# A change to a kernel

A Trainium2 kernel in Tile. Each change is traced through the code before it is run; then its result is given, and at the end why.

## The inputs

From the reference program:

~~~python
D_MODEL = 1024
BATCH = 1
SEQ = 512
DEPTH = 2
DEC_BATCH = 1
DEC_SEQ = 32
PAST_LEN = 512
CHUNK = 64
N_EVEN = (DEPTH + 1) // 2
N_ODD = DEPTH // 2
MIX_WIDTH = D_MODEL
SB_WIDTH = MIX_WIDTH // 2
SB_HEAD_DIM = 64
N_SB_HEADS = SB_WIDTH // SB_HEAD_DIM
SB_SCALE = SB_HEAD_DIM ** -0.5
Q_BLOCK = 128
D_RNN = MIX_WIDTH // 2
N_LRU_BLOCKS = 8
LRU_BLOCK = D_RNN // N_LRU_BLOCKS
CONV_W = 4
LRU_C = 8.0
IN_WIDTH = 3 * SB_WIDTH + 2 * D_RNN
POOL_WINDOWS = (2, 4, 8, 16)
N_POOL_GROUPS = len(POOL_WINDOWS)
POOL_GROUP = D_MODEL // N_POOL_GROUPS
POOL_BUF = max(POOL_WINDOWS) - 1
D_FF = -(-8 * D_MODEL // (3 * 256)) * 256
EPS = 1e-6
kernel_name = "stickbreak_rglru_pool_streaming_step"
_drawn_inputs = setup_inputs
def setup_inputs(seed: int = 0) -> dict:
    key = jax.random.key(seed)
    ks = jax.random.split(key, 32)
    def nrm(k, shape, scale=1.0):
        return jax.random.normal(k, shape, jnp.float32) * scale
    a0 = jax.random.uniform(ks[14], (N_EVEN, D_RNN), jnp.float32, minval=0.9, maxval=0.999) ** (1.0 / LRU_C)
    return {
        "x_prompt": nrm(ks[0], (BATCH, SEQ, D_MODEL)),
        "x_sample": nrm(ks[1], (DEC_BATCH, DEC_SEQ, D_MODEL)),
        "cache_sb_k": nrm(ks[2], (N_EVEN, DEC_BATCH, PAST_LEN, N_SB_HEADS, SB_HEAD_DIM)),
        "cache_sb_v": nrm(ks[3], (N_EVEN, DEC_BATCH, PAST_LEN, N_SB_HEADS, SB_HEAD_DIM)),
        "state_lru_h": nrm(ks[4], (N_EVEN, DEC_BATCH, D_RNN), 0.5),
        "state_lru_conv": nrm(ks[5], (N_EVEN, DEC_BATCH, CONV_W - 1, D_RNN)),
        "state_pool": nrm(ks[6], (N_ODD, DEC_BATCH, POOL_BUF, D_MODEL)),
        "hyb_w_in": nrm(ks[7], (N_EVEN, D_MODEL, IN_WIDTH), D_MODEL ** -0.5),
        "hyb_conv_w": nrm(ks[8], (N_EVEN, CONV_W, D_RNN), CONV_W ** -0.5),
        "hyb_conv_b": nrm(ks[9], (N_EVEN, D_RNN), 0.01),
        "hyb_rg_w": nrm(ks[10], (N_EVEN, N_LRU_BLOCKS, LRU_BLOCK, LRU_BLOCK), LRU_BLOCK ** -0.5),
        "hyb_rg_b": nrm(ks[11], (N_EVEN, D_RNN), 0.01),
        "hyb_ig_w": nrm(ks[12], (N_EVEN, N_LRU_BLOCKS, LRU_BLOCK, LRU_BLOCK), LRU_BLOCK ** -0.5),
        "hyb_ig_b": nrm(ks[13], (N_EVEN, D_RNN), 0.01),
        "hyb_lambda": jnp.log(a0) - jnp.log1p(-a0),
        "hyb_w_out": nrm(ks[15], (N_EVEN, MIX_WIDTH, D_MODEL), MIX_WIDTH ** -0.5),
        "pool_w": nrm(ks[16], (N_ODD, N_POOL_GROUPS, POOL_GROUP, POOL_GROUP), POOL_GROUP ** -0.5),
        "pool_scale": 1.0 + nrm(ks[17], (N_ODD, D_MODEL), 0.1),
        "norm_mix": 1.0 + nrm(ks[18], (DEPTH, D_MODEL), 0.1),
        "norm_ffn": 1.0 + nrm(ks[19], (DEPTH, D_MODEL), 0.1),
        "ffn_gate": nrm(ks[20], (DEPTH, D_MODEL, D_FF), D_MODEL ** -0.5),
        "ffn_up": nrm(ks[21], (DEPTH, D_MODEL, D_FF), D_MODEL ** -0.5),
        "ffn_down": nrm(ks[22], (DEPTH, D_FF, D_MODEL), D_FF ** -0.5),
        "norm_final": 1.0 + nrm(ks[23], (D_MODEL,), 0.1),
    }
def setup_inputs(seed=0):
    import zlib
    import numpy as np
    out = dict(_drawn_inputs(seed))
    spreads = {}
    factors = {'hyb_rg_b': 8.0, 'hyb_ig_b': 8.0}
    for name, (base, spread) in spreads.items():
        noise = np.random.default_rng([zlib.crc32(name.encode()), seed]).standard_normal(out[name].shape)
        drawn = base * np.exp(spread * noise) if base else spread * noise
        out[name] = __import__('jax').numpy.asarray(drawn.astype(out[name].dtype))
    for name, factor in factors.items():
        out[name] = (out[name] * factor).astype(out[name].dtype)
    return out
~~~

## The kernel

This version passes the check below. Parts that the changes do not touch are left out, as marked.

~~~python
import math
from contextlib import ExitStack
import concourse.bass as bass
import concourse.tile as tile
from concourse import mybir
from concourse.masks import make_identity
from concourse._compat import with_exitstack
F32 = mybir.dt.float32
F32R = mybir.dt.float32r
AF = mybir.ActivationFunctionType
ALU = mybir.AluOpType
P = 128
NS, NP = 32, 512
T = NS + NP
HN = T // 2
HALVES = ((0, slice(0, HN)), (1, slice(HN, T)))
LAST = (slice(0, NS + 256), slice(NS + 256, T))
# ... lines 18 to 26 left out
def kernel_body(
    ctx: ExitStack,
    tc: tile.TileContext,
    x_prompt, x_sample, cache_k, cache_v, st_h, st_conv, st_pool,
    w_in, conv_w, conv_b, rg_w, rg_b, ig_w, ig_b, lam, w_out,
    pool_w, pool_scale, norm_mix, norm_ffn, ffn_gate, ffn_up, ffn_down, norm_final,
    y_p, y_s, k_p, v_p, h_p, c_p, pl_p, k_s, v_s, h_s, c_s, pl_s,
):
    nc = tc.nc
    ve, ac, gp, pe = nc.vector, nc.scalar, nc.gpsimd, nc.tensor
# ... lines 37 to 44 stand in the diff
    lg, lp = opened("lp", "left")
    sl = ctx.enter_context(tc.tile_pool(name="sl", bufs=1, side="right"))
    hg, hp = opened("hp", "right")
    wg, wp = opened("wp", "right", 3)
    uid = [0]
    def nm(s):
        uid[0] += 1
        return f"{s}_{uid[0]}"
    def accp():
        return pacc.tile([P, 2, 512], F32, tag="acc", name=nm("acc"))
    def small(t="sm"):
        return psm.tile([P, 512], F32, tag=t, name=nm(t))
# ... lines 57 to 66 left out
    def phase(table):
        ins = ac.preload_act_table_set(table).ins
# ... lines 69 to 71 left out
    def act(*a, **k):
        i = ac.activation(*a, **k).ins
        for p in phases[0]:
            tc.add_manual_dep(i, p.name, nosync, reason="table")
        phases[1].append(i)
    W0 = w_in[0]
    xin = []
    for t in range(4):
        xt = scr(("sA", "sA", "sA", "sB", "sB")[t])
        nc.sync.dma_start(xt, x_prompt[0, P * t : P * (t + 1), :])
        xin.append(xt)
# ... lines 83 to 85 left out
    ac.dma_start(gvec, norm_mix[0].rearrange("(k p) -> k p", p=P))
# ... lines 87 to 110 left out
    for j in range(4):
        gp.affine_select(m01[32 * j : 32 * j + 32], m01[32 * j : 32 * j + 32], pattern=[[-1, NS]],
                         compare_op=ALU.is_gt, fill=0.0, base=0, channel_multiplier=1)
    mone = cst.tile([P, NS], F32, name="mone")
    gp.tensor_scalar(mone, m01, -1.0, 1.0, op0=ALU.mult, op1=ALU.add)
    cols0 = cst.tile([P, KD], F32, name="cols0")
    pc = small()
    pe.transpose(pc[:, :KD], gvec, ident[:KD, :KD])
    ve.tensor_copy(cols0, pc[:, :KD])
    cols = cst.tile([P, 96], F32, name="cols")
    col = lambda i: cols[:, i : i + 1] if i >= KD else cols0[:, i : i + 1]
    def load_w(src, nk):
        raw = wp.tile([P, 8, P], F32, tag="raw", name=nm("raw"))
        nc.sync.dma_start(raw[:, :nk], src.rearrange("(k p) m -> p k m", p=P))
        hi = wp.tile([P, 8, P], F32R, tag="whi", name=nm("whi"))
        ac.activation(hi[:, :nk], raw[:, :nk], AF.Copy)
        lo = wp.tile([P, 8, P], F32R, tag="wlo", name=nm("wlo"))
        ve.tensor_tensor(lo[:, :nk], raw[:, :nk], hi[:, :nk].bitcast(F32), op=ALU.subtract)
        return hi, lo
    def mm3(ps, w, wi, xh, xl, first, last, parts):
        wh, wl = w
        seq = [(wh, xh), (wh, xl), (wl, xh)]
        for j, (a, b) in enumerate(seq):
            for h, s in parts:
                pe.matmul(ps[:, h, : s.stop - s.start], lhsT=a[:, wi, :], rhs=b[:, s],
                          start=first and j == 0, stop=last and j == 2)
    def gemm_steps(ps, src, xh, xl, order=None, parts=HALVES):
        n = src.shape[0] // P
        step = 8 if n == 8 else n // 2
        w = [None]
        def one(pos, j, i):
            if j == 0:
                w[0] = load_w(src[pos * P : (pos + step) * P, :], step)
            mm3(ps, w[0], i, xh[pos + i], xl[pos + i], pos + j == 0, pos + j == n - 1, parts)
        return [lambda a=(pos, j, i): one(*a)
                for pos in range(0, n, step) for j, i in enumerate(order or range(step))]
# ... lines 147 to 149 left out
    x = big.tile([P, KD, T], F32, name="x")
    def finish_rs(ss, parts):
        rt = s2.tile([P, 8], F32, tag="rt", name=nm("rt"), bufs=1)
# ... lines 153 to 156 left out
    def spread(r, rt, ts):
        pb = small(), small()
        for t, s in enumerate(ts):
            n = s.stop - s.start
            o = pb[0][:, P * t : P * t + n] if t < 4 else pb[1][:, :n]
            pe.transpose(o, rt[:n, t : t + 1].to_broadcast([n, P]), ident[:n, :n])
        ac.activation(r[:, ts[0].start : ts[3].stop], pb[0], AF.Copy)
        ac.activation(r[:, ts[4]], pb[1][:, : ts[4].stop - ts[4].start], AF.Copy)
    class Norm:
        def __init__(self, gcol):
            self.gcol = gcol
            self.xh, self.xl = [], []
            self.acc = s2.tile([P, T + NS], F32, tag="nacc", name=nm("nacc"), bufs=1)[:, :T]
        def square(self, k):
            if k == 0:
                ac.activation(self.acc, x[:, k], AF.Square)
            else:
                t = s2.tile([P, T + NS], F32, tag="nsq", name=nm("nsq"), bufs=1)[:, :T]
                ac.activation(t, x[:, k], AF.Square)
                ve.tensor_add(self.acc, self.acc, t)
        def tiles(self, k):
            return [lp.tile([P, T], F32R, tag=f"x{p}{k}", name=nm("x" + p)) for p in "hl"]
        def split(self, k, f=None):
            g = col(self.gcol + k)
            h, l = self.tiles(k)
            (f or ac.activation)(h, x[:, k], AF.Copy, scale=g)
            ve.scalar_tensor_tensor(l, x[:, k], g, h.bitcast(F32), op0=ALU.mult, op1=ALU.subtract)
            self.xh.append(h)
            self.xl.append(l)
        def add(self, k):
            self.split(k)
            self.square(k)
        def rs_tok(self, parts):
            phase("sqrt_and_others")
            pr = small()
            sl = []
            for r0, c, a in parts:
                o = (slice(r0, r0 + a.shape[1]), c, c + 1)
                pe.matmul(pr[o[0], c : c + 1], lhsT=a, rhs=ones[:, 0:1], start=True, stop=True)
                sl.append(o)
            return finish_rs(pr, [(slice(0, P), 0, 4)] + sl[4:])
        def rs(self):
            r = self.r = s2.tile([P, T], F32, tag="rs", name=nm("rs"), bufs=1)
            ts = [slice(P * t, min(T, P * (t + 1))) for t in range(5)]
            rt = self.rs_tok([(0, t, self.acc[:, s]) for t, s in enumerate(ts)])
            spread(r, rt, ts)
    class Norm2(Norm):
        def tiles(self, k):
            b = fb(k, "xs")
            return rr(b[:, :T]), rr(b[:, T:])
    class Forms(Norm):
        names = ("b11", "n1", "n2", "b21", "t3", "t4", "b22")
        def __init__(self, gcol, t0):
            super().__init__(gcol)
            self.f, self.d, self.t0 = {}, {}, t0
        def tmp(self, i):
            b = hp.tile([P, T], F32, tag=f"h{'hl'[i % 2]}{self.t0 + i // 2}", name=nm("tmp"))
            return b[:, :HN], b[:, HN:]
        def form(self, n):
            if n not in self.f:
                i = 2 * self.names.index(n)
                if i == 12:
                    b = fb(12, n)
                    b = b[:, :1088], b[:, 1088:]
                else:
                    b = fb(i, n), fb(i + 1, n)
                self.f[n] = [rr(t).rearrange("p (k c) -> p k c", k=4) for t in b]
            return self.f[n]
        def put(self, n, j, src, scale=None):
            h, l = [t[:, j] for t in self.form(n)]
            if scale is None:
                ac.activation(h, src, AF.Copy)
                ve.tensor_tensor(l, src, h.bitcast(F32), op=ALU.subtract)
            else:
                ac.activation(h, src, AF.Copy, scale=scale)
                ve.scalar_tensor_tensor(l, src, scale, h.bitcast(F32), op0=ALU.mult, op1=ALU.subtract)
        def add(self, k):
            j, g = k % 4, col(self.gcol + k)
            x0, x1 = x[:, k, :HN], x[:, k, HN:]
            if k < 4:
# ... lines 237 to 239 left out
                self.put("b11", j, x0, g)
                ve.tensor_tensor(d, x0, x1, op=ALU.subtract)
                self.put("n1", j, d, g)
            else:
                d, g0 = self.d[j], col(self.gcol + j)
                (t, q), (r, _) = self.tmp(2 + 2 * (j % 3)), self.tmp(3 + 2 * (j % 3))
                ac.activation(t, x1, AF.Copy, scale=g)
                ve.scalar_tensor_tensor(q, d, g0, t, op0=ALU.mult, op1=ALU.add)
                self.put("n2", j, q, -1.0)
                self.put("b21", j, x0, g)
                ve.scalar_tensor_tensor(r, x[:, j, HN:], g0, t, op0=ALU.mult, op1=ALU.subtract)
                self.put("t3", j, r, -1.0)
                ve.scalar_tensor_tensor(q, x0, g, q, op0=ALU.mult, op1=ALU.subtract)
                self.put("t4", j, q, -1.0)
                self.put("b22", j, t)
            self.square(k)
    warm = accp()
# ... lines 257 to 259 left out
    for t in range(4):
        for h in range(2):
            px = small(("sm", "z")[h])
# ... lines 263 to 265 left out
    pxs = small()
# ... lines 267 to 269 left out
    for k in range(KD):
        n0.split(k, act)
    pc = small()
    pe.transpose(pc[:, :96], vec, ident[:96, :96])
    ve.tensor_copy(cols, pc[:, :96])
    junk = scr("sB")
    ss = cst.tile([P, 8], F32, name="ss")
    for t in range(4):
        ac.activation(junk, xin[t], AF.Square, accum_out=ss[:, t : t + 1])
# ... lines 279 to 299 left out
    ve.tensor_scalar(ly, lq_, 2.0, None, op0=ALU.add)
# ... lines 301 to 309 left out
    ve.scalar_tensor_tensor(sp, lq_, 2.0, ly2, op0=ALU.mult, op1=ALU.add)
# ... lines 311 to 313 left out
    ve.tensor_scalar(sp2, sp, 2.0, None, op0=ALU.mult)
# ... lines 315 to 318 left out
    for c in range(4):
# ... lines 320 to 327 left out
        Y = scr("sB")
# ... lines 329 to 377 left out
    def cached_k(p):
        pk = small()
# ... lines 380 to 383 left out
        ac.activation(kc, pk, AF.Copy)
        kcT.append(kc)
    mh = [hp.tile([P, T], F32R, tag=f"hh{p}", name=nm("mh")) for p in range(4)]
    ml = [hp.tile([P, T], F32R, tag=f"hl{p}", name=nm("ml")) for p in range(4)]
# ... lines 388 to 390 left out
    def stick(w, f):
        n = w.shape[1]
        r = f[:, ::-1]
        ve.tensor_tensor_scan(r, r, r, 1.0, op0=ALU.mult, op1=ALU.min)
        ve.tensor_mul(w[:, : n - 1], w[:, : n - 1], f[:, 1:n])
    def unit_z(p, i):
        N = P * (i + 1)
        wt, ft = scr("sA"), scr("sB")
        for r in range(2):
            s = slice(64 * r, 64 * r + 64)
            zp = small("z")
# ... lines 402 to 410 left out
            for t, fill in ((f, 1.0), (w, 0.0)):
                gp.affine_select(t[:, N - P :], t[:, N - P :], pattern=[[-1, P]], compare_op=ALU.is_gt, fill=fill,
# ... lines 413 to 415 left out
    def unit_t(p, i, r):
        N = P * (i + 1)
        pw = small()
# ... lines 419 to 421 left out
        ac.activation(wt[:, :N], pw[:, :N], AF.Copy)
        wts[p, i, r] = wt
    def unit_o(p, i):
        po = small()
# ... lines 426 to 430 left out
        ac.activation(mh[p][:, d], po[:, :P], AF.Copy)
        ve.tensor_tensor(ml[p][:, d], po[:, :P], mh[p][:, d].bitcast(F32), op=ALU.subtract)
    wts = {}
    def k_tok(p):
        pk = small()
# ... lines 436 to 438 left out
        ac.activation(ko, pk, AF.Copy)
        nc.sync.dma_start(k_p[0, 0].rearrange("(t p) h d -> p t (h d)", p=P)[:, :, P * p : P * (p + 1)],
                          ko.rearrange("p (t c) -> p t c", t=4))
    def k_smp(p):
        pk = small()
        pe.transpose(pk[:NS, :P], kT[p][:, 0:NS], ident)
        ks = big.tile([P, 512], F32, tag="ko", name=nm("ks"))
        ac.activation(ks[:NS, :P], pk[:NS, :P], AF.Copy)
        nc.sync.dma_start(k_s[0, 0].rearrange("t h d -> t (h d)")[:, P * p : P * (p + 1)], ks[:NS, :P])
    def v_tok(p):
        pk = small()
        for t in range(4):
            pe.transpose(pk[:, P * t : P * (t + 1)], vT[p][:, NS + P * t : NS + P * (t + 1)], ident)
        ac.activation(vtm[:, :, P * p : P * (p + 1)], pk.rearrange("p (t c) -> p t c", t=4), AF.Copy)
    def v_smp(p):
        pk = small()
        pe.transpose(pk[:NS, :P], vT[p][:, 0:NS], ident)
        ac.activation(vsm[:, P * p : P * (p + 1)], pk[:NS, :P], AF.Copy)
    vT = []
    parts = {}
    def split_in(name, p, t):
        i = 4 if name == "q" else 6
        h = hp.tile([P, 512], F32R, tag=f"hh{i}", name=nm(name + "h"))
        l = hp.tile([P, 512], F32R, tag=f"hh{i + 1}", name=nm(name + "l"))
        ac.activation(h, t[:, NS:T], AF.Copy)
        ve.tensor_tensor(l, t[:, NS:T], h.bitcast(F32), op=ALU.subtract)
        parts[name, p] = h, l
    def qkv(p):
        pq, pk, pv = accp, accp, accp
        def q_out(ps):
            q = hp.tile([P, T], F32, tag=f"hh{8 + p}", name=nm("q"))
            ve.scalar_tensor_tensor(half(q[:, :T]), ps[:, :, :HN], DH ** -0.5, rsv, op0=ALU.mult, op1=ALU.mult)
            qT.append(q)
            split_in("q", p, q)
        def k_out(ps):
            k = hp.tile([P, T], F32, tag=f"hl{8 + p}", name=nm("k"))
            ve.tensor_mul(half(k[:, :T]), ps[:, :, :HN], rsv)
            kT.append(k)
            split_in("k", p, k)
        def v_out(ps):
            v = s2.tile([P, T], F32, tag=("nacc", "nsq")[p % 2], name=nm("v"), bufs=1)
            ve.tensor_mul(half(v[:, :T]), ps[:, :, :HN], rsv)
            vT.append(v)
        return [f for j, out in enumerate((q_out, k_out, v_out))
                for f in steps(W0[:, 512 * j + P * p : 512 * j + P * (p + 1)], n0.xh, n0.xl, out)]
    def steps(src, xh, xl, out, **k):
        ps = []
        def first(f):
            ps.append(accp())
            fs.extend(gemm_steps(ps[0], src, xh, xl, **k))
        fs = []
        def go(j):
            if j == 0:
                first(None)
            fs[j]()
            if j == KD - 1:
                out(ps[0])
        return [lambda j=j: go(j) for j in range(KD)]
# ... lines 497 to 499 left out
    at = big.tile([P, P], F32, tag="at", name="at")
    def sample_z(r):
        s = slice(64 * r, 64 * r + 64)
        zp, zq = small("z"), small("z")
# ... lines 504 to 508 left out
        z, f = [scr(t)[:, :T] for t in ("sA", "sB")]
        for t, sg in ((f, -1.0), (z, 1.0)):
            act(t[:, 0:512], zp, AF.Sigmoid, scale=sg)
            act(t[:, 512:T], zq[:, :NS], AF.Sigmoid, scale=sg)
        ve.tensor_tensor(f[:, 512:T], f[:, 512:T], mone, op=ALU.max)
        ve.tensor_mul(z[:, 512:T], z[:, 512:T], m01)
        stick(z, f)
        wts["s", r] = z
    def sample_t(r, new):
        z = wts["s", r]
        pw = small()
        wt = s2.tile([P, 512], F32, tag="wt", name=nm("wt"))
        if new:
            pe.transpose(pw[:NS, :P], z[:, 512:T], ident)
            ac.activation(wt[:NS, :P], pw[:NS, :P], AF.Copy)
        else:
            for j in range(4):
                pe.transpose(pw[:, P * j : P * (j + 1)], z[:, P * j : P * (j + 1)], ident)
            ac.activation(wt, pw, AF.Copy)
        wts["s", r, new] = wt
    def sample_o(r):
        wt, wn = wts["s", r, 0], wts["s", r, 1]
        po = small()
# ... lines 532 to 536 left out
        for p in range(4):
            o = slice(32 * p, 32 * p + 32)
            ve.tensor_copy(at[o, 64 * r : 64 * r + 64], po[o, 64 * p : 64 * p + 64])
    def sample_out():
        pt = small()
        pe.transpose(pt[:, :P], at, ident)
        for p in range(4):
            ac.activation(mh[p][:, 0:NS], pt[:, NS * p : NS * (p + 1)], AF.Copy)
        for p in range(4):
            ve.tensor_tensor(ml[p][:, 0:NS], pt[:, NS * p : NS * (p + 1)], mh[p][:, 0:NS].bitcast(F32), op=ALU.subtract)
    def gate(c):
        def out(ps):
            g = hp.tile([P, T], F32, tag=f"hh{4 + c}", name=nm("G"))
            ve.tensor_mul(half(g), ps[:, :, :HN], rsv)
            t = s2.tile([P, T], F32, tag=("nacc", "nsq")[c % 2], name=nm("gt"), bufs=1)
            ac.activation(t, g, AF.Square, scale=0.044715 ** 0.5)
            ve.scalar_tensor_tensor(t, t, 1.0, g, op0=ALU.add, op1=ALU.mult)
            act(t, t, AF.Tanh, scale=(2.0 / math.pi) ** 0.5)
            ve.scalar_tensor_tensor(t, t, 1.0, g, op0=ALU.add, op1=ALU.mult)
            ve.scalar_tensor_tensor(t, t, 0.5, H[c], op0=ALU.mult, op1=ALU.mult)
            h = hp.tile([P, T], F32R, tag=f"hh{4 + c}", name=nm("mh"))
            l = hp.tile([P, T], F32R, tag=f"hl{4 + c}", name=nm("ml"))
            ac.activation(h, t, AF.Copy)
            ve.tensor_tensor(l, t, h.bitcast(F32), op=ALU.subtract)
            mh.append(h)
            ml.append(l)
        return steps(W0[:, 2048 + P * c : 2048 + P * (c + 1)], n0.xh, n0.xl, out)
    def add_x(ps, m):
        ve.tensor_add(half(x[:, m]), half(x[:, m]), ps[:, :, :HN])
    n1 = []
    def mix_out(m):
        def out(ps):
            add_x(ps, m)
            if m > 1:
                n1[0].add(m)
        return steps(w_out[0][:, P * m : P * (m + 1)], mh, ml, out, order=(4, 5, 6, 0, 1, 2, 7, 3))
    main = [f for p in range(4) for f in qkv(p)] + [f for c in range(4) for f in gate(c)]
# ... lines 574 to 581 left out
    free = 0
    for z, t, fs, a in sorted(us, key=lambda u: u[0]):
        t = max(z + 8, t, free)
        free = t + 3
        small_ones += [(z, fs[0], *a), (t, fs[1], *a, 0), (t + 1, fs[1], *a, 1), (free, fs[2], *a)]
    small_ones += [(free + 4, sample_out)]
    small_ones.sort(key=lambda e: e[0])
    with tc.manual_schedule(engines={mybir.EngineType.PE}):
        for n, f in enumerate(main):
            f()
            while small_ones and small_ones[0][0] <= n:
                _, g, *a = small_ones.pop(0)
                g(*a)
    assert not small_ones
    v_out()
    lg.__exit__(None, None, None)
# ... lines 598 to 621 stand in the diff
        def due(self, fp):
            k = (fp - 1) // 2
            fs = [f for f in (4 * k - 2, 4 * k - 1, 4 * k + 1, 4 * k) if f >= 0]
            return fs if fp else [], (0, 1) if fp == PAIRS else (1 - fp % 2,)
        def rows(self, fp):
            fs, hs = self.due(fp)
            for h in hs:
# ... lines 629 to 655 stand in the diff
                    for u, src in enumerate((ffn_gate, ffn_up)):
                        w = src[self.l][512 * kh : 512 * (kh + 1), P * f : P * (f + 1)].rearrange("(k p) m -> p k m", p=P)
                        if b:
# ... lines 659 to 673 stand in the diff
            self.blocks(n("t1"), (f1, 0), (f1, 1))
            self.blocks(n("a11"), (f0, 0))
# ... lines 676 to 737 stand in the diff
                sup.done((a, fp))
# ... lines 739 to 783 stand in the diff
                    (wh, wl), (a, b) = sup.row(f, m // 4), hid[f]
                    for j, (lt, r) in enumerate(((wh, a), (wh, b), (wl, a))):
                        pe.matmul(ps, lhsT=lt[:, c], rhs=r[:, s], start=i == 0 and j == 0,
# ... lines 787 to 814 stand in the diff
    TS = [(NS, P)] + [(NS + P - 15 + BW * t, P) for t in range(3)] + [(T - NL - 15, NL + 15), (0, NS)]
    bm = hp.tile([P, 4 * BW], F32, name="bm").rearrange("p (g c) -> p g c", g=4)
    bf = hp.tile([P, 512], F32, name="bf").rearrange("p (g c) -> p g c", g=4)
    bl = big.tile([P, 512], F32, tag="ko", name="bl")[:, : 4 * (NL + NS)].rearrange("p (g c) -> p g c", g=4)
    def band(o, win, off):
        n = o.shape[1]
        gp.affine_select(o, o, pattern=[[1, n]], compare_op=ALU.is_ge, fill=0.0, base=off, channel_multiplier=-1)
        gp.affine_select(o, o, pattern=[[-1, n]], compare_op=ALU.is_ge, fill=0.0, base=win - 1 - off, channel_multiplier=1)
# ... lines 823 to 850 left out
    def pool_load():
        wb = fb(8, "pw"), fb(9, "pw")
# ... lines 853 to 857 left out
    hist = big.tile([P, P], F32, tag="at", name="hist")[:, :120].rearrange("p (k t) -> p k t", k=KD)
    ptb = []
    def pool_hist(i):
        pw, hraw = pool["w"], pool["hraw"]
        if not i:
            ph = small()
            pe.transpose(ph[:, :120], hraw[:120, :P], ident[:120, :120])
            ve.tensor_copy(hist, ph[:, :120].rearrange("p (t k) -> p k t", k=KD))
            ptb.append(slot("pts"))
        phh = small()
# ... lines 868 to 870 left out
        ac.activation(ptb[0][32:47, 512 * i : 512 * (i + 1)], phh[32:47], AF.Copy)
    pwl = []
    n2 = []
    def after0(m, *_):
        if m == 0:
            n2.append(Norm2(8))
            pool["h"] = rr(fb(12, "pwh")[:, :2048])
            pool["lb"] = fb(10, "pwl"), fb(11, "pwl")
        n2[0].add(m)
        if m in (1, 2):
            pool_hist(m - 1)
        if m >= 4:
            g = m - 4
            pw = pool["w"]
            h = pool["h"][:, 512 * g : 512 * (g + 1)]
            ac.activation(h, pw[g], AF.Copy)
            pwl.append(rr(pool["lb"][g // 2][:, 512 * (g % 2) : 512 * (g % 2 + 1)]))
            ve.tensor_tensor(pwl[g], pw[g], h.bitcast(F32), op=ALU.subtract)
# ... lines 889 to 895 stand in the diff
    pts = [ptb[0][:, 512 * i : 512 * (i + 1)] for i in range(2)]
    na30 = cst.tile([P, 30], F32, name="na30")
    pst = cst.tile([P, KD, 30], F32, name="pst")
    for o, c0 in ((0, NS - 15), (15, T - 15)):
        ve.tensor_copy(na30[:, o : o + 15], n2.acc[:, c0 : c0 + 15])
        gp.tensor_mul(pst[:, :, o : o + 15], x[:, :, c0 : c0 + 15],
                      cols[:, 8:16].unsqueeze(2).to_broadcast([P, KD, 15]))
# ... lines 903 to 909 stand in the diff
            o = pi[:n, 256 * (k // 2 % 2) : 256 * (k // 2 % 2 + 1)]
            hi, lo = pwh[:, 256 * k : 256 * (k + 1)], pwl[k // 2][:, 256 * (k % 2) : 256 * (k % 2 + 1)]
            for j, (l, r) in enumerate(((n2.xh[k], hi), (n2.xl[k], hi), (n2.xh[k], lo))):
                pe.matmul(o, lhsT=l[:, c : c + n], rhs=r, start=k % 2 == 0 and j == 0, stop=k % 2 == 1 and j == 2)
    def pool_mid(pi, t, i, eng):
        n = TS[t][1]
        o = (pts[i] if t == 5 else ptm[t][:, 512 * i : 512 * (i + 1)])[:n]
        if eng:
            ve.tensor_scalar(o, pi[:n], rt[:n, t : t + 1], None, op0=ALU.mult)
        else:
            ac.activation(o, pi[:n], AF.Copy, scale=rt[:n, t : t + 1])
    def pool_state(hf):
        pq = small()
        for k in range(4):
            pe.transpose(pq[:30, P * k : P * (k + 1)], pst[:, 4 * hf + k, :], ident)
        so = s2.tile([P, 512], F32, tag="wt", name=nm("so"))
        ac.activation(so[:30], pq[:30], AF.Copy, scale=rt[:30, 6:7])
        gp.dma_start(pl_s[0, 0][:, 512 * hf : 512 * (hf + 1)], so[0:15])
        gp.dma_start(pl_p[0, 0][:, 512 * hf : 512 * (hf + 1)], so[15:30])
    n3 = Forms(16 + 8, 0)
    def pool_out(m):
# ... lines 931 to 933 left out
        pa, pb = small("z"), small()
        for o, l, r in (
            (pa[:, NS : NS + P], ptm[0][:, c], bf[:, g]),
            (pa[:, NS + P : HN], ptm[1][:, c], bm[:, g]),
            (pb[:, :BW], ptm[2][:, c], bm[:, g]),
            (pb[:, BW : 2 * BW], ptm[3][:, c], bm[:, g]),
            (pa[:, :NS], pts[i][:47, ci], bl[:47, g, NL:]),
            (pb[:, 2 * BW : HN], ptm[4][: NL + 15, c], bl[: NL + 15, g, :NL]),
        ):
            pe.matmul(o, lhsT=l, rhs=r, start=True, stop=True)
        for h, pp in enumerate((pa, pb)):
            xs = x[:, m, h * HN : (h + 1) * HN]
            ve.scalar_tensor_tensor(xs, pp[:, :HN], col(40 + m), xs, op0=ALU.mult, op1=ALU.add)
        n3.add(m)
    with tc.manual_schedule(engines={mybir.EngineType.PE}):
        ps = [(small(), 0), (small("z"), 0), (small("z"), 0)]
        for t in range(3):
            pool_in(ps[t][0], t, 0)
            if t == 2:
                rt = n2.rs_tok([(0, j, a2[:, c : c + n]) for j, (c, n) in enumerate(TS)] + [(0, 6, na30)])
        for t in range(3):
            pool_mid(ps[t][0], t, 0, t % 2)
# ... lines 956 to 971 stand in the diff
        prods = strassen(supply, n3, 0, first)
        for m in range(4, KD):
# ... lines 974 to 980 stand in the diff
        prods.pop(0)()
        prods.pop(0)()
        scales(n3)
        for f in prods:
            f()
    TT = [(slice(0, NS), y_s[0])] + [(slice(NS + P * t, NS + P * (t + 1)), y_p[0][P * t : P * (t + 1)]) for t in range(4)]
    def final(sup, hid):
        fs, _ = sup.due(PAIRS)
        grow = fb(0, "grow")[:, :D]
        gp.dma_start(grow, norm_final.rearrange("(o d) -> o d", o=1).to_broadcast([P, D]))
        fss = cst.tile([P, 16], F32, name="fss")
        fin = {}
        def begin(t):
            s, _ = TT[t]
            n = s.stop - s.start
# ... lines 996 to 1003 stand in the diff
        def add(t, fs, stop):
            s, _ = TT[t]
            n = s.stop - s.start
            for h in range(2):
                for i, f in enumerate(fs):
                    (wh, wl), (a, b) = sup.row(f, h), hid[f]
                    for j, (lt, r) in enumerate(((a, wh), (b, wh), (a, wl))):
                        pe.matmul(fin[t][h][:n], lhsT=lt[:, s], rhs=r, start=False,
                                  stop=stop and i == len(fs) - 1 and j == 2, skip_group_check=True)
        def out(t):
            s, dst = TT[t]
            n = s.stop - s.start
            y = slot("y")
            q = fss[:n, 3 * t : 3 * t + 3]
            for h in range(2):
                ac.activation(y[:n, 512 * h : 512 * (h + 1)], fin[t][h][:n], AF.Square, accum_out=q[:, h : h + 1])
# ... lines 1020 to 1022 left out
            for h in range(2):
                c = slice(512 * h, 512 * (h + 1))
                ve.scalar_tensor_tensor(y[:n, c], fin[t][h][:n], q[:, 2:3], grow[:n, c], op0=ALU.mult, op1=ALU.mult)
                (ac if h else nc.sync).dma_start(dst[:, c], y[:n, c])
            give(y)
        phase("sqrt_and_others")
        for t in range(3):
            begin(t)
            add(t, fs[:-1], False)
        for t in range(3):
            add(t, fs[-1:], True)
            out(t)
        for t in range(3, 5):
# ... lines 1036 to 1042 stand in the diff
    "hyb_w_in", "hyb_conv_w", "hyb_conv_b", "hyb_rg_w", "hyb_rg_b", "hyb_ig_w", "hyb_ig_b", "hyb_lambda", "hyb_w_out",
    "pool_w", "pool_scale", "norm_mix", "norm_ffn", "ffn_gate", "ffn_up", "ffn_down", "norm_final",
]
_OUTS = [
    ((1, 512, 1024), "float32"), ((1, 32, 1024), "float32"),
    ((1, 1, 512, 8, 64), "float32"), ((1, 1, 512, 8, 64), "float32"),
    ((1, 1, 512), "float32"), ((1, 1, 3, 512), "float32"), ((1, 1, 15, 1024), "float32"),
    ((1, 1, 32, 8, 64), "float32"), ((1, 1, 32, 8, 64), "float32"),
    ((1, 1, 512), "float32"), ((1, 1, 3, 512), "float32"), ((1, 1, 15, 1024), "float32"),
]
def kernel(**inputs):
# ... lines 1054 to 1060 left out
    for name in _INS:
        a = _np.ascontiguousarray(inputs[name])
        arrays[f"in_{name}_dram"] = a
        args.append(nc.dram_tensor(f"in_{name}_dram", a.shape, _mybir.dt.from_np(a.dtype), kind="ExternalInput").ap())
    for i, (shape, dtype) in enumerate(_OUTS):
        dt = _mybir.dt.from_np(_np.dtype(dtype))
        args.append(nc.dram_tensor(f"out_{i}_dram", shape, dt, kind="ExternalOutput").ap())
# ... lines 1068 to 1071 left out
~~~

## The check

Each version is built for the chip and then run in the instruction-level simulator with its race detector on. The run must end, and the outputs must be finite and agree with the reference within bounds. A version can fail by a data race, a semaphore race, a deadlock, NaN or inf, wrong values, a read of memory that it has not written, or a refusal by the build. The simulator fills memory that was never written with NaN and refuses most reads of bytes that still belong to an earlier tile. Tile gives a tile its slot at its first write; tiles of one tag take their slots in the order in which the code first writes them, while other ready work may be reordered; a deadlock over slots is found when the kernel is built. The race detector takes semaphore waits and drains, with what follows from them, as order. Queue order serves between TensorE's matmuls and transposes, except in the row-tile case below; on another engine it does not order a compute instruction's write after an earlier compute instruction's read, whatever the distance. It also counts as data races, when nothing orders them, two engines on one PSUM bank and 32-partition quadrant, reads included; two matmuls from different row tiles of one tiling mode into one bank and quadrant; and two Pool instructions in which different Q7 cores both read or both write the same 16 partitions, the cores being counted from each operand's start partition. A wait on an engine's compute instruction covers its earlier compute instructions. Most reads of SBUF or PSUM bytes last written under another tensor's name are refused, padding included.

## Change 1, to the kernel above

~~~diff
--- before.py
+++ after.py
@@ -37,8 +37,9 @@
     cst = ctx.enter_context(tc.tile_pool(name="cst", bufs=1))
     big = ctx.enter_context(tc.tile_pool(name="big", bufs=1))
     s2 = ctx.enter_context(tc.tile_pool(name="s2", bufs=2))
-    pacc = ctx.enter_context(tc.tile_pool(name="pacc", bufs=2, space=bass.MemoryType.PSUM))
     psm = ctx.enter_context(tc.tile_pool(name="psm", bufs=2, space=bass.MemoryType.PSUM))
+    pguard = tc.tile_pool(name="pacc", bufs=2, space=bass.MemoryType.PSUM, reuse_waits="tile")
+    pacc = pguard.__enter__()
     def opened(name, side, bufs=1):
         guard = tc.tile_pool(name=name, bufs=bufs, side=side, reuse_waits="tile")
         return guard, guard.__enter__()
@@ -598,24 +599,38 @@
     lp2 = ctx.enter_context(tc.tile_pool(name="lp2", bufs=1, side="left", reuse_waits="tile"))
     def fb(i, n):
         return lp2.tile([P, 2176 if i == 12 else 1088], F32, tag=f"fb{i}", name=nm(n))
-    spare, held = [(0, i) for i in range(6)], {}
-    clock = [0]
+    spare, held = list(range(6)), {}
     def slot(n, dt=F32):
-        spare.sort()
-        when, i = spare.pop(0)
+        i = spare.pop(0)
         t = (sl if i < 6 else sl2).tile([P, 1024], dt, tag=f"w{i}", name=nm(n))
         held[id(t)] = t, i
-        clock.append(when)
         return t
-    def give(*ts, when=None):
+    def give(*ts):
         for t in ts:
-            spare.append((clock[0] if when is None else when, held.pop(id(t))[1]))
+            spare.append(held.pop(id(t))[1])
     v = lambda ap: ap.rearrange("p (u k m) -> p u k m", u=2, k=4)
     PAIRS = DFF // P // 2
+    class Steps:
+        def __init__(self):
+            self.now, self.todo = 0, []
+        def later(self, n, f):
+            self.todo.append((self.now + n, f))
+        def tick(self, sup=None):
+            self.now += 1
+            due = [t for t in self.todo if t[0] <= self.now]
+            self.todo = [t for t in self.todo if t[0] > self.now]
+            for _, f in due:
+                f()
+            if sup:
+                sup.ahead()
+        def flush(self):
+            while self.todo:
+                self.tick()
+    beat = Steps()
     class Supply:
         def __init__(self, l):
-            self.l, self.raw, self.w, self.at = l, {}, {}, {}
-            self.steps = []
+            self.l, self.raw, self.w, self.due_at = l, {}, {}, {}
+            self.loads, self.work = [], []
             for fp in range(PAIRS):
                 self.pair(fp)
             self.rows(PAIRS)
@@ -629,27 +644,24 @@
                 for f in fs[::2]:
                     r = ffn_down[self.l][P * (f // 2 * 2) : P * (f // 2 * 2 + 2), 512 * h : 512 * (h + 1)]
                     r = r.rearrange("(i p) c -> p i c", p=P)
-                    self.load((f // 2, h), lambda t, r=r: bool(nc.sync.dma_start(t.rearrange("p (i c) -> p i c", i=2), r)))
+                    self.load((f // 2, h), lambda t, r=r: nc.sync.dma_start(t.rearrange("p (i c) -> p i c", i=2), r))
                     self.split((f // 2, h), (f // 2, h))
         def row(self, f, h):
             return [t.rearrange("p (i c) -> p i c", i=2)[:, f % 2] for t in self.need((f // 2, h))]
-        def free(self, ns, when):
-            give(*[self.raw.pop(n) for n in ns], when=when)
-        def load(self, n, f):
+        def load(self, n, f, wait=5):
             def go():
-                t = self.raw[n] = slot(f"r{n[0]}")
-                self.at[n] = clock.pop() + 20 * f(t)
-            self.steps.append((1, go))
+                self.raw[n] = slot(f"r{n[0]}")
+                f(self.raw[n])
+                self.due_at[n] = beat.now + wait
+            self.loads.append((n, go))
         def split(self, n, *drop):
             def go():
-                raw = self.raw[n]
-                hi = slot(f"h{n[0]}", F32R)
+                hi, lo, raw = slot(f"h{n[0]}", F32R), slot(f"l{n[0]}", F32R), self.raw[n]
                 ac.activation(hi, raw, AF.Copy)
-                lo = slot(f"l{n[0]}", F32R)
                 ve.tensor_tensor(lo, raw, hi.bitcast(F32), op=ALU.subtract)
                 self.w[n] = hi, lo
-                self.free(drop, max(self.at[n], clock.pop(), clock.pop()) + 16)
-            self.steps.append((2, go))
+                give(*[self.raw.pop(d) for d in drop])
+            self.work.append((2, (n,), go))
         def blocks(self, n, *which):
             def go(t):
                 for b, (f, kh) in enumerate(which):
@@ -659,15 +671,14 @@
                             gp.dma_start(v(t)[:, u], w, accum_op=ALU.add)
                         else:
                             nc.sync.dma_start(v(t)[:, u], w)
-                return len(which)
-            self.load(n, go)
+            self.load(n, go, 3 + 4 * len(which))
         def add(self, n, a, b, *drop):
             def go():
                 t = self.raw[n] = slot(f"r{n[0]}")
                 ve.tensor_add(t, self.raw[a], self.raw[b])
-                self.at[n] = max(self.at[a], self.at[b], clock.pop()) + 8
-                self.free(drop, self.at[n])
-            self.steps.append((1, go))
+                self.due_at[n] = beat.now + 1
+                give(*[self.raw.pop(d) for d in drop])
+            self.work.append((1, (a, b), go))
         def pair(self, fp):
             n = lambda s: (s, fp)
             f0, f1 = 2 * fp, 2 * fp + 1
@@ -676,62 +687,71 @@
             self.split(n("a11"))
             self.split(n("t1"))
             self.add(n("t2"), n("t1"), n("a11"), n("t1"), n("a11"))
+            self.blocks(n("t3"), (f1, 0), (f0, 0))
+            self.split(n("t2"))
             self.rows(fp)
-            self.split(n("t2"))
-            self.blocks(n("t3"), (f1, 0), (f0, 0))
             self.blocks(n("a12"), (f0, 1))
+            self.split(n("t3"), n("t3"))
             self.split(n("a12"))
             self.add(n("t4"), n("t2"), n("a12"), n("t2"), n("a12"))
-            self.split(n("t3"), n("t3"))
             self.blocks(n("a22"), (f1, 1))
             self.split(n("a22"), n("a22"))
             self.split(n("t4"), n("t4"))
-        def step(self):
-            self.steps.pop(0)[1]()
-        def fill(self):
-            while self.steps and len(spare) >= self.steps[0][0]:
-                self.step()
+        def run(self):
+            self.work.pop(0)[2]()
+        def begin(self):
+            self.loads.pop(0)[1]()
+        def ready(self):
+            return self.work and len(spare) >= self.work[0][0] and all(r in self.raw for r in self.work[0][1])
+        def ahead(self):
+            if self.ready() and len(self.w) < 6 and all(self.due_at[r] <= beat.now for r in self.work[0][1]):
+                self.run()
+            while self.loads and len(spare) > 2 and len(self.raw) < 5:
+                self.begin()
         def need(self, n):
             while n not in self.w:
-                self.step()
+                if self.ready():
+                    self.run()
+                else:
+                    self.begin()
             return self.w[n]
         def done(self, n):
             give(*self.w.pop(n))
-            self.fill()
     supply = Supply(0)
-    supply.fill()
+    supply.need(("t1", 0))
     n1.append(Forms(16, 8))
     n1[0].add(0)
     n1[0].add(1)
     for m in range(2, KD):
         for f in mix_out(m):
             f()
-    for guard in (wg, hg):
+    for guard in (wg, hg, pguard):
         guard.__exit__(None, None, None)
     hp = ctx.enter_context(tc.tile_pool(name="hp2", bufs=1, side="right", reuse_waits="tile"))
     sc = ctx.enter_context(tc.tile_pool(name="sc2", bufs=2, side="right", reuse_waits="tile"))
     sl2 = ctx.enter_context(tc.tile_pool(name="sl2", bufs=1, side="right", reuse_waits="tile"))
-    spare += [(0, i) for i in range(6, 17)]
-    ORDER = (("a11", "b11"), ("t1", "n1"), ("t2", "n2"), ("a12", "b21"), ("t3", "t3"), ("a22", "t4"), ("t4", "b22"))
+    spare += range(6, 17)
+    pone = ctx.enter_context(tc.tile_pool(name="pone", bufs=4, space=bass.MemoryType.PSUM, reuse_waits="tile"))
+    def one(n):
+        return pone.tile([P, 512], F32, tag="one", name=nm(n))
+    ORDER = (("a11", "b11"), ("t1", "n1"), ("t2", "n2"), ("t3", "t3"), ("a12", "b21"), ("a22", "t4"), ("t4", "b22"))
     def strassen(sup, nin, fp, hid):
         st = {}
         def product(i, u):
             if i == 0 and u == 0:
                 st["s"], st["u"] = [sc.tile([P, 2 * T], F32, tag=t, bufs=1, name=nm(t)).rearrange("p (f c) -> p f c", f=2) for t in "su"]
             if i == 0:
-                st["xy", u] = accp()
                 st["abc", u] = [sc.tile([P, HN], F32, tag=t, name=nm(t)) for t in "abc"]
-            if i == 1:
-                st["z", u] = small("z")
+            bank = "XZXXYXZ"[i]
+            first = i in (0, 1, 4)
+            if first:
+                st[bank, u] = (small("z") if bank == "Z" else one("xy"))[:, :HN]
+            o = st[bank, u]
             a, b = ORDER[i]
             (wh, wl), (bh, bl) = [v(w) for w in sup.need((a, fp))], nin.form(b)
-            X, Y = st["xy", u][:, 0, :HN], st["xy", u][:, 1, :HN]
-            Z = st["z", u][:, :HN] if i else None
-            o = (X, Z, X, Y, X, X, Z)[i]
-            first = i in (0, 1, 3)
+            beat.tick(sup)
             mms = [m for k in range(4) for m in ((wh[:, u, k], bh[:, k]), (wh[:, u, k], bl[:, k]))]
             mms += [(wl[:, u, k], bh[:, k]) for k in range(4)]
-            clock[0] += len(mms)
             for n, (lt, r) in enumerate(mms):
                 pe.matmul(o, lhsT=lt, rhs=r, start=first and n == 0, stop=n == 11, skip_group_check=True)
             if u:
@@ -739,45 +759,55 @@
             pa, pb, pc = st["abc", u]
             s, out = st["s"], st["u" if u else "s"]
             h0, h1 = slice(0, HN), slice(HN, T)
+            def gate(j):
+                ve.tensor_mul(s[:, j, h1], s[:, j, h1], nin.r[:, h1])
+                beat.later(1, lambda: act(s[:, j], s[:, j], AF.Silu))
+                beat.later(2 if j else 1, lambda: ve.tensor_mul(s[:, j], s[:, j], nin.r))
             if i == 0:
-                ac.activation(pa, X, AF.Copy)
+                ac.activation(pa, o, AF.Copy)
             elif i == 2:
-                ac.activation(pb, X, AF.Copy)
+                ac.activation(pb, o, AF.Copy)
             elif i == 3:
-                ve.tensor_tensor(out[:, 0, h0], Y, pa, op=ALU.add)
+                ac.activation(pc, o, AF.Copy)
+                Z = st["Z", u]
+                beat.later(1, lambda: ve.scalar_tensor_tensor(out[:, 1, h1], Z, -1.0, pc, op0=ALU.mult, op1=ALU.subtract))
             elif i == 4:
-                ac.activation(pc, X, AF.Copy)
-                ve.scalar_tensor_tensor(out[:, 1, h1], Z, -1.0, pc, op0=ALU.mult, op1=ALU.subtract)
+                ve.tensor_tensor(out[:, 0, h0], o, pa, op=ALU.add)
+                if not u:
+                    beat.later(1, lambda: ve.tensor_mul(s[:, 0, h0], s[:, 0, h0], nin.r[:, h0]))
             elif i == 5 and u == 0:
-                ve.scalar_tensor_tensor(s[:, 1, h0], X, -1.0, nin.r[:, h0], op0=ALU.mult, op1=ALU.mult)
-                ve.tensor_mul(s[:, 1, h1], s[:, 1, h1], nin.r[:, h1])
-                act(s[:, 1], s[:, 1], AF.Silu)
-                ve.tensor_mul(s[:, 1], s[:, 1], nin.r)
+                ve.scalar_tensor_tensor(s[:, 1, h0], o, -1.0, nin.r[:, h0], op0=ALU.mult, op1=ALU.mult)
+                gate(1)
             elif i == 5:
-                ve.scalar_tensor_tensor(out[:, 1, h0], X, -1.0, s[:, 1, h0], op0=ALU.mult, op1=ALU.mult)
-                ve.tensor_mul(out[:, 1, h1], out[:, 1, h1], s[:, 1, h1])
-                hidden(out[:, 1], 1)
+                def up():
+                    ve.scalar_tensor_tensor(out[:, 1, h0], o, -1.0, s[:, 1, h0], op0=ALU.mult, op1=ALU.mult)
+                    ve.tensor_mul(out[:, 1, h1], out[:, 1, h1], s[:, 1, h1])
+                beat.later(1, up)
+                hidden(2, out[:, 1], 1)
+            elif i == 6 and u == 0:
+                ve.tensor_tensor(s[:, 0, h1], o, pb, op=ALU.add)
+                gate(0)
             elif i == 6:
-                ve.tensor_tensor(out[:, 0, h1], Z, pb, op=ALU.add)
-                if u == 0:
-                    ve.tensor_mul(s[:, 0], s[:, 0], nin.r)
-                    act(s[:, 0], s[:, 0], AF.Silu)
-                    ve.tensor_mul(s[:, 0], s[:, 0], nin.r)
-                else:
-                    ve.tensor_mul(out[:, 0], out[:, 0], s[:, 0])
-                    hidden(out[:, 0], 0)
-        def hidden(t, i):
+                ve.tensor_tensor(out[:, 0, h1], o, pb, op=ALU.add)
+                beat.later(1, lambda: ve.tensor_mul(out[:, 0], out[:, 0], s[:, 0]))
+                hidden(1, out[:, 0], 0)
+        def hidden(n, t, i):
             f = 2 * fp + i
             a, b = [hp.tile([P, T], F32R, tag=f"h{p}{f % 6}", name=nm("h" + p)) for p in "hl"]
-            ac.activation(a, t, AF.Copy)
-            ve.tensor_tensor(b, t, a.bitcast(F32), op=ALU.subtract)
-            hid[f] = a, b
+            def low():
+                ve.tensor_tensor(b, t, a.bitcast(F32), op=ALU.subtract)
+                hid[f] = a, b
+            beat.later(n, lambda: ac.activation(a, t, AF.Copy))
+            beat.later(n + 1, low)
         return [lambda i=i, u=u: product(i, u) for i in range(7) for u in range(2)]
     def ffn(sup, nin, after=None, first=None, last=None, mid=()):
-        hid = first or {}
+        hid = {} if first is None else first
         def down(fp):
             fs, hs = sup.due(fp)
-            def one(m, hf, s):
+            def bank(m, hf, s):
+                beat.tick(sup)
+                while any(f not in hid for f in fs):
+                    beat.tick(sup)
                 c = slice(P * (m % 4), P * (m % 4 + 1))
                 ps = small()[:, :HN]
                 for i, f in enumerate(fs):
@@ -787,28 +817,29 @@
                                   stop=i == len(fs) - 1 and j == 2)
                 xs = x[:, m, s]
                 ve.tensor_add(xs, xs, ps)
-                clock[0] += 3 * len(fs)
                 if hf:
                     if fp == PAIRS:
                         after(m)
                     if m % 4 == 3:
                         for f in fs[::2]:
                             sup.done((f // 2, m // 4))
-            return [lambda a=(m, hf, s): one(*a) for h in hs for m in range(4 * h, 4 * h + 4) for hf, s in HALVES] if fs else []
+            return [lambda a=(m, hf, s): bank(*a) for h in hs for m in range(4 * h, 4 * h + 4) for hf, s in HALVES] if fs else []
         for fp in range(PAIRS):
-            if fp or not first:
+            if fp or first is None:
                 prods, sums = strassen(sup, nin, fp, hid), down(fp)
                 for n, f in enumerate(prods):
                     if n == 4 and fp < len(mid):
                         mid[fp]()
                     f()
-                    if n > 2 and sums:
-                        sums.pop(0)()
+                    for _ in range(0 if n < 5 else 3 if n == 5 else 1):
+                        if sums:
+                            sums.pop(0)()
         if last:
             last()
         if after:
             for f in down(PAIRS):
                 f()
+        beat.flush()
         return hid
     BW = HN - NS - P
     NL = 512 - P - 3 * BW
@@ -889,7 +920,9 @@
     def scales(n):
         n.rs()
         phase("silu_and_others")
-    with tc.manual_schedule(engines={mybir.EngineType.PE}):
+    ET = mybir.EngineType
+    queues = {ET.PE, ET.DVE, ET.Activation, ET.SP}
+    with tc.manual_schedule(engines=queues):
         ffn(supply, n1[0], after0, last=pool_load, mid=(lambda: scales(n1[0]), bands))
     n2 = n2[0]
     pwh = pool["h"]
@@ -903,7 +936,7 @@
     a2 = n2.acc
     ptm = [slot("ptm") for t in range(5)]
     supply = Supply(1)
-    supply.fill()
+    supply.need(("t1", 0))
     def pool_in(pi, t, i):
         c, n = TS[t]
         for k in range(4 * i, 4 * i + 4):
@@ -956,16 +989,16 @@
         todo = [(3, 0), (4, 0), (5, 0), (0, 1), (1, 1), (2, 1), (3, 1), (4, 1), (5, 1)]
         for j, (t, i) in enumerate(todo):
             if j % 2 == 0:
-                pa = accp()
-            pool_in(pa[:, j % 2], t, i)
+                pa = one("pa"), one("pb")
+            pool_in(pa[j % 2], t, i)
             if j % 2:
                 for b, (t, i) in enumerate(todo[j - 1 : j + 1]):
-                    pool_mid(pa[:, b], t, i, b)
+                    pool_mid(pa[b], t, i, b)
             if j == 5:
                 pool_out(0)
             if j == 7:
                 pool_out(1)
-        pool_mid(pa[:, 0], 5, 1, 0)
+        pool_mid(pa[0], 5, 1, 0)
         pool_out(2)
         pool_out(3)
         first = {}
@@ -974,7 +1007,6 @@
             pool_out(m)
             if m == 7:
                 give(*ptm, *ptb)
-                supply.fill()
             if m in (4, 6):
                 pool_state(m == 6)
             prods.pop(0)()
@@ -996,8 +1028,7 @@
             if t in (0, 3):
                 fin[t] = small(), small()
             else:
-                a = accp()
-                fin[t] = a[:, 0], a[:, 1]
+                fin[t] = one("fa"), one("fb")
             for m in range(KD):
                 pe.matmul(fin[t][m // 4][:n, P * (m % 4) : P * (m % 4 + 1)], lhsT=x[:, m, s], rhs=ident, is_transpose=True,
                           start=m % 4 == 0, stop=False, skip_group_check=True)
@@ -1036,7 +1067,7 @@
             begin(t)
             add(t, fs, True)
             out(t)
-    with tc.manual_schedule(engines={mybir.EngineType.PE}):
+    with tc.manual_schedule(engines=queues):
         final(supply, ffn(supply, n3, first=first))
 _INS = [
     "x_prompt", "x_sample", "cache_sb_k", "cache_sb_v", "state_lru_h", "state_lru_conv", "state_pool",
~~~

### Trace

1. Hunks in order.
- Pools: `pacc` (PSUM, tag "acc", 2 × 2 banks) opens after `psm` as `pguard` and can now be closed.
- `slot`/`give`: the clock goes; `spare` is a FIFO of indices for tags `w0..w16`. A new `Steps` object `beat` defers emission.
- `Supply`: `steps` splits into `loads` and `work`; `ahead` and `ready` are new, and `need` gets a new body; the order in `pair` changes; `fill` goes.
- After `mix_out`: `pguard` closes and `pone` opens (PSUM, tag "one", bufs=4).
- `strassen`: `ORDER` swaps entries 3 and 4; X and Y come from `one("xy")`; epilogues are deferred with `beat.later`.
- `ffn`: `bank` ticks until `hid` is filled; the pacing of `sums` changes; `beat.flush()` at the end.
- `manual_schedule` now covers PE, DVE, Activation and SP for both `ffn` calls.
- Pool phase and `final`: `accp()` becomes pairs of `one`.

2. PSUM space. `psm` holds "sm" ×2 and "z" ×2, 4 banks. `pacc` has the other 4 until `pguard` closes, then `pone` takes 4 × 1 bank. The total stays 8. `pacc` is the last PSUM pool opened and the first closed. The remaining printed `accp()` callers (`warm`, `steps`) precede the close.

3. Algebra under the new order. `"XZXXYXZ"` maps i = 0,2,3,5 to X (a11, t2, t3, a22), i = 1,6 to Z (t1, t4) and i = 4 to Y (a12). The old code summed the same products per bank. `pc` is copied after t3, and `Z − pc` logic reads Z holding only t1, as before. `first = i in (0, 1, 4)` gives each fresh bank its `start`. Each group owns its bank, so no start clears another group's bits, the hazard in the Trainium skill, page "PSUM — Partial Sum Buffer".

4. Deferred work by tick. In pair fp, product n = 2i+u ticks at its start; call that tick Tn.
- n=6 defers the Z read to T7, emitted before Z is written again at n=12. n=7 defers to T8.
- n=8 writes `s[:,0,h0]`; its scaling by `nin.r` runs at T9. `gate(0)` at n=12 scales only h1, so each half is scaled once before Silu.
- n=10: `gate(1)` puts Silu at +1 and the multiply at +2. With no down ticks these are T11 and T12. n=11 puts `up` at T12. The multiply entered `todo` first, so `up` reads the finished `s[:,1]`. The copy follows at T13 and `low` at T14.
- n=12: Silu and multiply both at T13, in list order. n=13 defers `out[:,0] * s[:,0]` and the copy to T14, `low` to T15.
- T14 and T15 are n=0 and n=1 of the next pair. Its new "s" tile is first written at n=6 and "u" at n=7, after these last reads.

5. `nin.r` at first use. In layer 0, `mid[0]` runs at n==4, and the first use is n=8. In layer 1 the pops give n=0..3 in the `m` loop, two more, then `scales(n3)`, so `r` exists before n=8. In that first pair T14 and T15 fall inside `ffn`, since `beat` is global.

6. PSUM slots. Per pair "one" is taken by X0 (n=0), X1 (n=1), Y0 (n=8), Y1 (n=9): four tiles for four slots. X0's last read is at n=10, X1's in `up` at T12, Y's at n=8 and 9. The next pair's X0 comes after all of these. For "z", Z0 and Z1 are last read at n=12 and 13. In the pool phase j=4 takes two slots that `pool_mid` read at j=1. In layer 1, `pool_out(5)` takes "z" before n=2, `pool_out(6)` and `pool_out(7)` alternate with Z0: at m=6 one "z" slot holds Z0 (n=2 ran at m=6 after `pool_out`), and at m=7 `pa` takes the other and is freed before Z1 at n=3. In `final`, t=1 and 2 fill four slots, and t=4 follows `out(1)`.

7. Pacing of `sums`. One half gives 4 × 2 = 8 banks; n=5 emits 3 and n=6..10 emit 5, so all 8 are emitted. With fp=1, k=0, `fs` = [1, 0], filled by T15. With fp=5, k=2, `fs` = [6,7,9,8]; 8 and 9 come from pair 4. Tags `f % 6`: pair 6 writes f=13 into the tag of f=7 after n=11, and down(6) finishes reading f=7 at n=10.

8. Slot lists at the first `supply.need(("t1", 0))`, with six slots. Loads t1 and a11 take w0 and w1, the a11 split w2 and w3, the t1 split w4 and w5. `spare` is empty and `need` returns; eleven more slots join before the first tick.

9. Can `need` pop an empty `spare`? `begin()` runs when the head of `work` lacks slots or raws. `ahead` loads only while `len(spare) > 2` and `len(raw) < 5`, and splits only while `len(self.w) < 6`. From 17 slots, six pairs plus five raws is the full 17. The a11 and t1 splits drop nothing, so `spare` can reach 0 there.
- Pair 0, layer 0: T0 loads t3, a12, a22 (spare 8). T1 adds t2 (spare 9), loads t1′ (8). T2 splits t2 (6); `done(a11)` and `done(t1)` return 4.
- A low `spare` with a missing `w` entry needs many entries in `w`, and those are earlier in `work` order than the missing one. Row pairs are held from the split after t2 until n=10 at `m % 4 == 3`: two pairs, four slots. At n=6 t2 is done, so `w` holds two rows, raws at most five: 9 slots used, 8 spare for t3.
- Layer 1 starts with `ptm` (5) and `ptb` (1) held, 11 spare; `need` uses 6. T0 loads up to three while `spare > 2`, leaving 2. T1 adds t2 (3), loads one (2), `done(a11)` gives 4. T2 splits t2 (2), then m=7 returns six slots.
- At fp=PAIRS both halves need four row pairs; `need` runs them in order, and half 0 is given back at m=3.

10. Reuse of a given slot. `sup.done` follows the matmul emission, and `give` follows the reading instruction. A tag's new tile is first written after all reads of the old one are emitted. So the waits for these slots point backwards in program order, which is the order forced on four queues, and no cycle forms over them. `hi` and `lo` are taken before the raw is dropped, so they never share its tag. The GpSimd accumulate DMA touches the same tile as the preceding sync DMA, a dependency Tile tracks.

11. Partial reads of X. `ac.activation(pc, o, AF.Copy)` at i=3 and the later matmul at i=5 touch one tile; Tile serialises same-bank pairs of two engines within a tensor. The DVE read of Z and the ACT read of X are in different banks.

12. Left out: the bodies of `bands` and `pool_load` between lines 823 and 857 and part of `phase` (lines 69 to 71), so manual table edges under the Activation schedule are not checked; `act` only adds edges to earlier `phase` instructions.

13. Weighing. No certain fault appeared. The riskiest new access is the deferred `up`, which reads X1 and `s[:,1]`; `beat.later(2 if j else 1, ...)` queued ahead of `beat.later(1, up)` closes it. With down ticks absent after n=10 the order T11, T12 holds in every pair. The residual risk is a slot shortage or a build deadlock under the wider manual schedule. The forecast is a pass.

Verdict before the run: it passes the check (chance of passing: 66 in 100).

### Result

The version passed the check.

## Why change 1 passed

A near version read memory that it had not written, or went out of bounds:

~~~text
RuntimeError: Attempt to read data for sbuf tensor hl_1057_7395 (id: 772) accessed memory that's potentially conflicting with
  - hl_902_6248 (line 796, id: 659)
~~~

From that version to this one:

~~~diff
--- before.py
+++ after.py
@@ -705,7 +705,7 @@
             return self.work and len(spare) >= self.work[0][0] and all(r in self.raw for r in self.work[0][1])
         def ahead(self):
-            if self.ready() and all(self.due_at[r] <= beat.now for r in self.work[0][1]):
+            if self.ready() and len(self.w) < 6 and all(self.due_at[r] <= beat.now for r in self.work[0][1]):
                 self.run()
-            while self.loads and len(spare) > 2 and len(self.raw) < 6:
+            while self.loads and len(spare) > 2 and len(self.raw) < 5:
                 self.begin()
         def need(self, n):
@@ -794,14 +794,19 @@
         def hidden(n, t, i):
             f = 2 * fp + i
-            a, b = hid[f] = [hp.tile([P, T], F32R, tag=f"h{p}{f % 6}", name=nm("h" + p)) for p in "hl"]
+            a, b = [hp.tile([P, T], F32R, tag=f"h{p}{f % 6}", name=nm("h" + p)) for p in "hl"]
+            def low():
+                ve.tensor_tensor(b, t, a.bitcast(F32), op=ALU.subtract)
+                hid[f] = a, b
             beat.later(n, lambda: ac.activation(a, t, AF.Copy))
-            beat.later(n + 1, lambda: ve.tensor_tensor(b, t, a.bitcast(F32), op=ALU.subtract))
+            beat.later(n + 1, low)
         return [lambda i=i, u=u: product(i, u) for i in range(7) for u in range(2)]
     def ffn(sup, nin, after=None, first=None, last=None, mid=()):
-        hid = first or {}
+        hid = {} if first is None else first
         def down(fp):
             fs, hs = sup.due(fp)
             def bank(m, hf, s):
                 beat.tick(sup)
+                while any(f not in hid for f in fs):
+                    beat.tick(sup)
                 c = slice(P * (m % 4), P * (m % 4 + 1))
                 ps = small()[:, :HN]
@@ -821,5 +826,5 @@
             return [lambda a=(m, hf, s): bank(*a) for h in hs for m in range(4 * h, 4 * h + 4) for hf, s in HALVES] if fs else []
         for fp in range(PAIRS):
-            if fp or not first:
+            if fp or first is None:
                 prods, sums = strassen(sup, nin, fp, hid), down(fp)
                 for n, f in enumerate(prods):
~~~

The weak place is `down(PAIRS)` in layer 0. `D_FF` is 2816, so `PAIRS` is 11 and `due(11)` gives `fs` = [18, 19, 21, 20]. The last product of pair 10 calls `hidden(1, out[:, 0], 0)` for f=20: the copy into `a` comes one tick later, the subtract into `b` two ticks later. The first `bank` ticks once on entry.

In the near version `a, b = hid[f] = [...]` published the pair at once, so that bank's matmul with `(wh, b)` was emitted before any write of `b`. The rule comes from the check: a tile gets its slot at its first write, and most reads of bytes still belonging to an earlier tile are refused. The message fits: one `hl` tile read over another `hl` tile. It gives no f; likely f=20 over f=14, both `f % 6` = 2.

Here `low` sets `hid[f] = a, b` after the subtract, and `while any(f not in hid for f in fs): beat.tick(sup)` holds the matmuls back. Before the change, `hidden` wrote both tiles on the spot. Earlier `down` calls start at n == 5, past both ticks, and `final` follows `beat.flush()`.

Late publishing leaves `first` empty when layer 1 enters `ffn`, hence `first is None`; the old tests with late publishing were not run.

On a chip. No chip run of this version is shown, and a pass in the simulator leaves that open.

The trace in hindsight. No step decided the real risk: `down(PAIRS)` was traced only for its row pairs, in step 9, and the `hid` loop appears only in step 1.
- Step 3, "`Z − pc`": the line computes −Z − `pc`.
- Step 4, "n=0 and n=1 of the next pair": after pair 10 these ticks come from `bank` or `flush`. In the same step, T7, T8 and T9 hold only in pair 0: from pair 1 the banks after products 6, 7 and 8 tick first. The "s" and "u" tiles are not first written at n=6 and n=7 either, since those writes are deferred by one tick; they still follow the last reads.
- Step 9, "T1 adds t2", both layers: t1 is due 3 + 4×2 = 11 ticks after its load, so `need` runs the add and split at n=4.
- Step 13, "down ticks absent after n=10": from pair 1, the eighth bank ticks after product 10; the multiply still precedes `up`.

Step 9's bound at n=6 takes five raws as the limit, which `begin` called from `need` does not test; step 12 rested on left-out lines. The pass settles slot shortage and build deadlock.

To carry over. When a change defers the write of a tile to a later emission step, check for each consumer, above all the tail after the last loop trip, that its read is emitted only after the write.
